# A change to a kernel

A Trainium2 kernel in raw Bass. Each change is traced through the code before it is run; then its result is given, and at the end why.

## The inputs

From the reference program:

~~~python
D_MODEL = 1024
BATCH = 1
SEQ = 512
DEPTH = 2
HEAD_DIM = 64
N_HEADS = D_MODEL // HEAD_DIM
N_MIXERS = 4
GROUP_HEADS = N_HEADS // N_MIXERS
GROUP_WIDTH = GROUP_HEADS * HEAD_DIM
D_FF = 4 * D_MODEL
NORM_EPS = 1e-6
Q_BLOCK = 128
NEG_INF = -1e30
FORCE = 1e30
TINY = 1e-30
N_BUCKETS = 32
MAX_DISTANCE = 128
N_BIAS_HEADS = 3 * GROUP_HEADS
MOBA_BLOCK = 256
MOBA_TOPK = 3
MOBA_Q_CHUNK = 64
NSA_KV_DIM = HEAD_DIM
CMP_LEN = 32
CMP_STRIDE = 16
CMP_HIDDEN = 256
SLC_LEN = 64
SLC_TOPN = 4
WINDOW = 512
DIFF_HALF = HEAD_DIM // 2
SPLIT_SIZES = ((GROUP_WIDTH,) * 3
               + (GROUP_WIDTH,) * 3
               + (GROUP_WIDTH,)
               + (NSA_KV_DIM,) * 6
               + (3 * GROUP_HEADS,)
               + (GROUP_WIDTH,) * 3)
D_IN = sum(SPLIT_SIZES)
D_FF_2 = 2816
D_POOL = 256
POOL_WINDOWS = (2, 4, 8, 16)
POOL_GROUP = D_POOL // len(POOL_WINDOWS)
D_CONV = 256
CONV_WIDTH = 3
NA_HEADS = 8
NA_HEAD_DIM = 64
D_NA = NA_HEADS * NA_HEAD_DIM
def setup_inputs(seed=0):
    out = dict(first_inputs(seed))
    for name, value in second_inputs(seed + 1).items():
        if name != "x":
            out[name + "_2"] = value
    return out
def setup_inputs(seed=0):
    import zlib
    import numpy as np
    out = dict(_drawn_inputs(seed))
    spreads = {}
    factors = {'cmp_pos_k': 23.094,
     'cmp_pos_v': 3.044,
     'diff_lambda': 15.2,
     'pool_scale_2': 3.249,
     'rpb_2': 64.0}
    for name, (base, spread) in spreads.items():
        noise = np.random.default_rng([zlib.crc32(name.encode()), seed]).standard_normal(out[name].shape)
        drawn = base * np.exp(spread * noise) if base else spread * noise
        out[name] = jnp.asarray(drawn.astype(out[name].dtype))
    for name, factor in factors.items():
        out[name] = (out[name] * factor).astype(out[name].dtype)
    return out
~~~

## The kernel

This version passes the check below. Parts that the changes do not touch are left out, as marked.

~~~python
import math
from collections import namedtuple
from contextlib import ExitStack
import numpy as np
import concourse.bass as bass
from concourse import mybir
ALU = mybir.AluOpType
ACT = mybir.ActivationFunctionType
AX = mybir.AxisListType
F32 = mybir.dt.float32
F32R = mybir.dt.float32r
P = 128
# ... lines 13 to 17 left out
HEAD = 64
HEADS = 4
GROUP = HEADS * HEAD
PAIRS = HEADS // 2
# ... lines 22 to 33 left out
DIFF_HALF = HEAD // 2
# ... lines 35 to 39 left out
NA_COLS = 16
# ... lines 41 to 45 left out
NA_KEYS = [n * P for _, n in NA_TILES]
# ... lines 47 to 58 left out
R_ATT, R_OUT = 8, NC // SLOTS
# ... lines 60 to 78 left out
GP_OUT2 = GP_NA + NA_PIECES // 2
GP_FFN2 = GP_OUT2 + NC // 2
GPS2 = GP_FFN2 + GP_FFN
GP_B2 = GP_SETUP + DEPTH * GPS1
SPLITS1, SPLITS2 = 1, 4
SPLIT_B2 = DEPTH * SPLITS1 + 1
ST_ATT, ST_MLP = range(2)
STAGES1 = 2
ST_FINAL = 1 + DEPTH * STAGES1
ST_B2 = ST_FINAL + 1
ST_FFN1, ST_NA, ST_OUT2, ST_FFN2 = range(4)
STAGES2 = 4
ST_END = ST_B2 + DEPTH * STAGES2
NA_UNITS = NA_PAIRS * NT
NA_STEPS = NA_UNITS + 2
NA_ORDER = ["v0", "q0", "k0"]
for _p in range(1, NA_PAIRS):
    NA_ORDER += [f"v{_p}", f"q{_p}", f"k{_p}", ("s0", "s1", "s4")[_p - 1]]
NA_ORDER += ["s6", "s5", "s7", "s2", "s3"]
NA_AT = {name: n for n, name in enumerate(NA_ORDER)}
assert len(NA_ORDER) == NA_PIECES
OUT2_ORDER = (4, 5, 6, 7, 2, 3, 0, 1)
STATS = 8
GATE_LOW = 32
A_ORDER = ("c s w g p0 p1 C0 C1 v0 C2 C3 q0 C4 C5 k0 C6 C7 v1 "
           "q1 k1 v2 q2 k2 v3 q3 k3 v4 q4 k4 v5 q5 k5").split()
A_AT = {name: n for n, name in enumerate(A_ORDER)}
A_BANK = {name: n for n, name in enumerate(name for name in A_ORDER if name[0] != "C")}
assert len(A_ORDER) == R_ATT * SLOTS
STREAM = A_ORDER[A_AT["k2"]:]
Unit = namedtuple("Unit", "kind stage pair t part")
UNITS = [Unit("nsa", pair, pair, t, branch) for pair in range(PAIRS) for branch in range(2) for t in range(NT)]
UNITS += [Unit("stick", 2 + pair, pair, t, 0) for pair in range(PAIRS) for t in range(NT)]
UNITS += [Unit("diff", 4 + pair, pair, t, hh) for pair in range(PAIRS) for t in range(NT) for hh in range(2)]
UNITS += [Unit("moba", 6 + pair, pair, t, 0) for pair in range(PAIRS) for t in range(NT)]
N_UNITS = len(UNITS)
N_STEPS = N_UNITS + 3
STAGES_A = 8
FIRST = [min(u for u, x in enumerate(UNITS) if x.stage == stage) for stage in range(STAGES_A)]
LAST = [max(u for u, x in enumerate(UNITS) if x.stage == stage) for stage in range(STAGES_A)]
CHUNK = [4, 5, 0, 1, 6, 7, 2, 3]
def group_of(u):
    return UNITS[u].stage, UNITS[u].part if UNITS[u].kind == "nsa" else 0
GROUP_START = [max(v for v in range(u + 1) if v == 0 or group_of(v - 1) != group_of(v)) for u in range(N_UNITS)]
ENDS_GROUP = [u == N_UNITS - 1 or group_of(u) != group_of(u + 1) for u in range(N_UNITS)]
DIFFS = range(FIRST[4], LAST[5] + 1)
QUADS = range(DIFFS.start + 2, DIFFS.stop, 2)
def with_first_of_quad(u):
    return u - 1 in QUADS
QUADS_IN_OUTP = (FIRST[4] + 4, FIRST[5] + 4, FIRST[5] + 6)
def opens_pair(u):
    return u not in DIFFS and UNITS[u].t == 0
# ... lines 131 to 136 stand in the diff
def ring_slot(u):
    if u < STICKS.start:
        return u % RING
    if u in STICKS:
        return (u - STICKS.start) % 2
    return (3, 0, 1, 2)[(u - STICKS.stop) % RING]
def logits_slot(u):
    return (RING, 2, 3)[(u - STICKS.start) % 3]
SLOT_OF = [ring_slot(u) for u in range(N_UNITS)]
READ_BY = [logits_slot(u) if u in STICKS else SLOT_OF[u] for u in range(N_UNITS)]
HELD_BY = [max([v for v in range(u) if READ_BY[v] == READ_BY[u]], default=None) for u in range(N_UNITS)]
SUMS_HELD_BY = [max([v for v in range(u) if v not in STICKS and SLOT_OF[v] == SLOT_OF[u]], default=None)
                if u in STICKS[0:2] else None for u in range(N_UNITS)]
def spread_over(counts, first):
    return [first + i for i, n in enumerate(counts) for _ in range(n)]
LEAD = 2
FILL_STEP = spread_over((LEAD + 2, 2, 2, 2, 2, 2, 0, 2, 2, 2, 0, 3, 2, 2, 0, 3,
                         3, 4, 4, 4, 3, 4, 3, 4, 4, 4, 2, 2, 2, 2, 2, 2, 1), 0)
assert len(FILL_STEP) == NC * len(STREAM)
PIECE_STEP = {name: FILL_STEP[NC * n + NC - 1] for n, name in enumerate(STREAM)}
MIX_ORDER = CHUNK
OUT_A, OUT_B = 4, 4
assert OUT_A + OUT_B == NC
OUT_STEP = spread_over((2, 0, 2, 2, 2, 2, 2, 2, 2, 1, 2, 2, 2, 1, 2, 2, 2, 2), 33)
assert len(OUT_STEP) == OUT_A * NC
def closes_piece(y):
    return (y + 1) % NC == 0
HIGH_STEP = [31, 31, 31, 32, 39, 47, 47]
LOW_STEP = [31, 32, 32, 33, 40, 47, 48]
MAPS1 = NORMS1 = TRS1 = 2 * N_UNITS
def columns(**widths):
    at, out = 0, {}
    for name, w in widths.items():
        out[name] = (at, at + w)
        at += w
    return out, at
CONST, CONST_W = columns(ident=P, ones=P, neg_rows=12, head_ones=P, strict=SEQ, cover=N_SLC, past=NT * N_SLC,
                         force=NT * N_SLC, earlier=N_SLC * N_SLC, inv_count=2 * SEQ, mask_inner=NA_REACH, mask_first=NA_EDGE, mask_last=NA_EDGE)
PAR1, PAR1_W = columns(norm_attn=NC, norm_mlp=NC, final_norm=NC, pos=CMP_LEN, subln=1, lam_init=2,
                       lam=4 * DIFF_HALF, w2k=2 * HEAD, w2v=2 * HEAD)
PAR2, PAR2_W = columns(ln_g=3 * NC, ln_b=3 * NC, pool_scale=2, conv=6, pool_w=2 * HEAD)
def emit(nc, x_in, weights, const_in, bucket_in, par1_in, par2_in, table_in, rpb_in, out):
    with ExitStack() as ctx:
        def sb(name, shape, dtype=F32):
            return ctx.enter_context(nc.sbuf_tensor(name, shape, dtype))
        def sem(name):
            return ctx.enter_context(nc.semaphore(name))
        bias_rows = nc.dram_tensor("bias_rows", (12, SEQ + P), F32, kind="Internal").ap()
        bias_scratch = nc.dram_tensor("bias_scratch", (12, P, SEQ + P), F32, kind="Internal").ap()
        xT = sb("xT", [P, NC, SEQ])
        with ExitStack() as mixed_ctx:
            scaledH = mixed_ctx.enter_context(nc.sbuf_tensor("scaledH", [P, NC, SEQ], F32R))
# ... lines 189 to 235 left out
        ring = cut(2 * RING * SEQ).rearrange("p (b s) -> p b s", b=2 * RING)
        score, prob = ring[:, 0:2, :], ring[:, 2:2 * RING, :]
# ... lines 238 to 269 left out
        logits = {2: ring[:, 4:6, :], 3: ring[:, 6:8, :], RING: pair_bias[:, :, 0:SEQ]}
        def logits_of(u):
            return logits[logits_slot(u)]
        def weights_of(u):
            if u in STICKS:
                return logits_of(u)
            return ring[:, 2 * SLOT_OF[u]:2 * SLOT_OF[u] + 2, :]
# ... lines 277 to 279 left out
            return rows[:, 0, :], rows[:, 1, :], v_nat_odd
        def tiles_of(unit):
            return (unit.t + 1) * P
        bucket = side[:, 4:6, :].rearrange("p b s -> p (b s)")[0:N_BUCKETS + 1, 0:SEQ + P]
        vec = turned1[0:12, 0:SEQ + P]
        squares = space[:, 16:16 + NC, :]
        evac = space[:, 24:26, :]
        raw = space[:, 26:28, :]
        chunk_squares = space[:, 28:30, :]
        stat = rows[:, 1, :]
        square_sum, variance = space[:, 30, :], space[:, 31, :]
        last_square = space[:, 30, :]
        place2 = [0]
        def bit(n):
            place2[0] += n
            assert place2[0] <= 1024
            return small[:, place2[0] - n:place2[0]]
        negmax, denom, recip = bit(STATS), bit(STATS), bit(STATS)
        lam2, lam_pair, lam_eps, lam_tmp, subln = bit(2), bit(2), bit(1), bit(2), bit(1)
        lam_scale, lam_one = lam_pair[:, 0:1], lam_pair[:, 1:2]
        gates = bit(NT * 12).rearrange("p (t g) -> p t g", t=NT)
        over_gates = bit(NT * 12).rearrange("p (t g) -> p t g", t=NT)
        lam_over = bit(2)
        kc_diag = bit(2 * CMP_PAD)
        imp = bit(NT * N_SLC).rearrange("p (t j) -> p t j", t=NT)
        rank = bit(NT * N_SLC).rearrange("p (t j) -> p t j", t=NT)
        sel_neg = bit(NT * N_SLC).rearrange("p (t j) -> p t j", t=NT)
        cmax, csum = bit(NT * HEADS), bit(NT * HEADS)
        eps_norm, eps_ln, one_col = bit(1), bit(1), bit(1)
        lam_prod = bit(2 * DIFF_HALF)
        gx = bit(4 * CMP_PAD).rearrange("p (g n) -> p g n", g=4)
        gt = bit(4 * CMP_PAD).rearrange("p (g n) -> p g n", g=4)
        h1v = sb("h1v", [P, 2, HEADS, CMP_PAD])
        vc_diag = sb("vc_diag", [P, GROUP])
        beats = score[:, 0, :].rearrange("p (b n) -> p b n", b=2)
        share = sb("share", [P, P], F32R)
        tab33 = sb("tab33", [N_BUCKETS + 1, 12])
        def bank(name):
            return ctx.enter_context(nc.psum_tensor(name, [P, SEQ], F32))
        acc = [bank("acc0"), bank("acc1")]
        scp = [bank("score0"), bank("score1")]
        trp = [bank("trans0"), bank("trans1")]
        outp, spare = bank("outp"), bank("spare")
        def quad_banks(u):
            return [*scp, trp[1], outp if u in QUADS_IN_OUTP else spare]
        def score_bank(u, b):
            return quad_banks(u - 1)[2 + b] if with_first_of_quad(u) else scp[b]
        w_loaded = [sem(f"w_loaded{s}") for s in range(SLOTS)]
        pieces_done, half_streamed = sem("pieces_done"), sem("half_streamed")
        evacuated = [sem("evacuated0"), sem("evacuated1")]
        const_rest = sem("const_rest")
        const_loaded, table_loaded = sem("const_loaded"), sem("table_loaded")
# ... lines 332 to 337 stand in the diff
        plain_hi_read, plain_lo_read = sem("plain_hi_read"), sem("plain_lo_read")
        x_stat_ready = sem("x_stat_ready")
        last_squared, next_rounded = sem("last_squared"), sem("next_rounded")
        centre_summed, centre_ready, centre_out, first_centred = (
            sem("centre_summed"), sem("centre_ready"), sem("centre_out"), sem("first_centred"))
        squares_added, half_added, tail_squared, mean_squared, var_ready = (
            sem("squares_added"), sem("half_added"), sem("tail_squared"), sem("mean_squared"), sem("var_ready"))
        hid_ready, relu_ready = sem("hid_ready"), sem("relu_ready")
        bias_stored = [sem(f"bias_stored{n}") for n in range(3)]
        rows_stored, t5_loaded, stored = sem("rows_stored"), sem("t5_loaded"), sem("stored")
        pe_end, act_end, dve_end, pool_end = sem("pe_end"), sem("act_end"), sem("dve_end"), sem("pool_end")
        x_turned, vec_ready, vec_copied, tab_set = (sem("x_turned"), sem("vec_ready"), sem("vec_copied"),
                                                            sem("tab_set"))
        scaled_hi, scaled_lo, out_done = sem("scaled_hi"), sem("scaled_lo"), sem("out_done")
        squared, summed, rstd_ready = sem("squared"), sem("summed"), sem("rstd_ready")
        chunk_squared, square_added = sem("chunk_squared"), sem("square_added")
        stat_ready, ln_stat_ready = sem("stat_ready"), sem("ln_stat_ready")
        ln_summed, ln_squared, ln_var, ln_rstd, ln_scaled = (
            sem("ln_summed"), sem("ln_squared"), sem("ln_var"), sem("ln_rstd"), sem("ln_scaled"))
        lam_dots, lam_exps = sem("lam_dots"), sem("lam_exps")
        v_ready = sem("v_ready")
        v_turned, v_copied = sem("v_turned"), sem("v_copied")
        bias_loaded = [None if a is None else sem(f"bias_loaded{n}") for n, a in enumerate(stage_bias)]
        bias_ready = sem("bias_ready")
        scores_ready, biased, exped, normed = sem("scores_ready"), sem("biased"), sem("exped"), sem("normed")
        sel_done, sel_ready = sem("sel_done"), sem("sel_ready")
        transposed, pt_ready, pv_done = sem("transposed"), sem("pt_ready"), sem("pv_done")
        sb_sums, sb_arg, stage_read = sem("sb_sums"), sem("sb_arg"), sem("stage_read")
        df_sq, df_sum, df_rstd, df_done = sem("df_sq"), sem("df_sum"), sem("df_rstd"), sem("df_done")
        mix_hi, mix_lo = sem("mix_hi"), sem("mix_lo")
        hid_out, hid_turned, low_cleared = sem("hid_out"), sem("hid_turned"), sem("low_cleared")
        ns_turned, ns_keys, blocks_ready, hid_sq, hid_poly, hid_exp, gelu_ready = (
            sem("ns_turned"), sem("ns_keys"), sem("blocks_ready"), sem("hid_sq"),
            sem("hid_poly"), sem("hid_exp"), sem("gelu_ready"))
        cmp_kv, cmp_copied, cmp_scores, cmp_shift, cmp_exp, pc_ready, pc_turned, pc_copied, imp_ready = (
            sem("cmp_kv"), sem("cmp_copied"), sem("cmp_scores"), sem("cmp_shift"), sem("cmp_exp"),
            sem("pc_ready"), sem("pc_turned"), sem("pc_copied"), sem("imp_ready"))
        gate_exp, gate_folded = sem("gate_exp"), sem("gate_folded")
        silu_ready = sem("silu_ready")
        pooled, pool_mm = sem("pooled"), sem("pool_mm")
        pair_read, gated = sem("pair_read"), sem("gated")
        out_turned, out_copied = sem("out_turned"), [sem(f"out_copied{n}") for n in range(3)]
        out_ready = sem("out_ready")
        def big_pad(n, wide):
            return big[:, n * wide:(n + 1) * wide]
        block = ctx.enter_context(nc.Block())
        def settle(eng, *waits):
            waits = [(s, eng.compute_val(value)) for s, value in waits]
            eng.wait_ge(const_loaded, 16)
            for s, value in waits:
                eng.wait_ge(s, value)
# ... lines 389 to 408 left out
        def _(sp):
            first = CONST["neg_rows"][1]
            sp.dma_start(const[:, 0:first], const_in[:, 0:first]).then_inc(const_loaded, 16)
            def piece(offset, width, slot, split):
                if split is not None:
                    sp.wait_ge(split_done, split)
                sp.dma_start(wraw[:, slot, 0:width], bass.AP(weights.tensor, offset, [[width, P], [1, width]])
# ... lines 416 to 463 left out
        def _(pe):
# ... lines 465 to 609 left out
            def attention(layer):
# ... lines 611 to 724 left out
                def quad(u):
                    pair, t = UNITS[u].pair, UNITS[u].t
                    width = tiles_of(UNITS[u])
                    q, k, _ = cores[UNITS[u].stage - 2]
                    if u == FIRST[UNITS[u].stage]:
# ... lines 730 to 733 left out
                    if u in QUADS_IN_OUTP:
                        pe.wait_ge(stage_read, layer * STAGES_A + UNITS[u - 2].stage)
                    else:
                        pe.wait_ge(v_copied, layer * 6 + (6 if u > PIECE_STEP["v5"] + 2 else 5))
                    for n, bank in enumerate(quad_banks(u)):
                        rows_of = slice(DIFF_HALF * n, DIFF_HALF * (n + 1))
                        pe.matmul(bank[:, 0:width], q[rows_of, t * P:(t + 1) * P], k[rows_of, 0:width],
# ... lines 741 to 749 left out
                def first_scores(u):
                    x = UNITS[u]
# ... lines 752 to 756 left out
                    if x.kind != "nsa" and u == FIRST[x.stage]:
# ... lines 758 to 766 left out
                def product(u, b):
                    x = UNITS[u]
                    if x.kind == "nsa":
                        q, k, rows_of = side[:, 4 + x.pair, :], side[:, 1 + x.part, :], slice(HEAD * b, HEAD * (b + 1))
                    else:
                        q, k, _ = cores[x.stage - 2]
                        first = HEAD * x.part + DIFF_HALF * b if x.kind == "diff" else HEAD * b
                        rows_of = slice(first, first + (DIFF_HALF if x.kind == "diff" else HEAD))
                    pe.matmul(scp[b][:, score_cols(u)], q[rows_of, x.t * P:(x.t + 1) * P], k[rows_of, 0:tiles_of(x)],
                              start=True, stop=True).then_inc(scores_ready, 1)
                def turn(u):
                    x = UNITS[u]
# ... lines 779 to 782 left out
                    for b in range(1 if x.kind == "diff" else 2):
                        pe.wait_ge(normed, at + (2 * u + 2 if x.kind == "diff" else 2 * u + b + 1))
# ... lines 785 to 787 left out
                        mm.then_inc(transposed, 2 if x.kind == "diff" else 1)
                def values(u):
                    x, start = UNITS[u], GROUP_START[u]
                    if start == FIRST[x.stage]:
                        if x.kind != "nsa":
# ... lines 793 to 796 left out
                    opens, closes = x.kind != "nsa" or x.part == 0, x.kind != "nsa" or x.part == 1
                    if x.kind == "nsa" and x.part == 0:
# ... lines 799 to 803 left out
                    for j in range(NT):
                        for hh in range(2):
                            if x.kind == "nsa":
# ... lines 807 to 813 left out
                def out_group(d, order, first_block, first_piece, m):
                    pe.wait_ge(evacuated[m % 2], gp + m // 2)
                    for n, k in enumerate(order):
                        block = first_block + n
                        index = R_ATT * SLOTS + first_piece + block // NC
                        if block % NC == 0 or n == 0:
                            pe.wait_ge(split_done, done + (index + 1))
                        if d == 0:
                            pe.wait_ge(mix_lo, layer * NC + (MIX_ORDER.index(k) + 1))
                        w = slice(block % NC * P, (block % NC + 1) * P)
                        mm = three(acc[m % 2][:, :], index % SLOTS, w, k, n == 0, n == len(order) - 1)
# ... lines 825 to 835 left out
                for i in range(N_STEPS):
                    if i < N_UNITS:
# ... lines 838 to 847 left out
                    if 2 <= i < N_UNITS + 2:
# ... lines 849 to 884 left out
            def neighbourhood(layer):
# ... lines 886 to 901 left out
                def turn(u):
                    n = NA_TILES[u % NT][1]
                    for hh in range(2):
                        pe.wait_ge(normed, nb + (2 * u + hh + 1))
# ... lines 906 to 1037 left out
        def _(act):
            def copy(to, src, scale=1.0):
                return act.activation(to, src, ACT.Copy, scale=scale)
            def power(rs, src, scale, eps, n_ready):
                act.activation(rs, src, ACT.Ln, scale=scale, bias=eps)
                act.drain()
                act.activation(rs, rs, ACT.Exp, scale=-0.5).then_inc(n_ready, 1)
# ... lines 1045 to 1084 left out
            def layer_norm(m, at, which, rounds):
                act.wait_ge(ln_summed, m + 1)
                for half in halves:
                    act.activation(variance[:, half], scp[0][:, half], ACT.Square, scale=1.0 / D_MODEL
# ... lines 1089 to 1117 left out
            def attention(layer):
# ... lines 1119 to 1125 left out
                def out_of(name):
                    m = A_BANK[name]
                    act.wait_ge(pieces_done, done + (A_AT[name] + 1))
                    scale = 1.0
                    if name[0] == "v":
                        to = vT
                    elif name[0] in "qk":
                        core = int(name[1])
                        to = cores[core]["qk".index(name[0])]
                        if name[0] == "q":
                            scale = (DIFF_HALF if core in (2, 3) else HEAD) ** -0.5
                    elif name[0] == "p":
                        to, scale = side[:, 4 + int(name[1]), :], HEAD ** -0.5
                    else:
                        to = side[:, "cswg".index(name), :]
                    src = trp[m % 2] if name in "wg" else acc[m % 2]
                    copy(to, src[:, :], scale).then_inc(evacuated[m % 2], 1)
# ... lines 1143 to 1165 left out
                act.activation(gates, outp[:, :].rearrange("p (t g) -> p t g", t=NT)[:, :, 0:12], ACT.Exp,
                               scale=-1.0).then_inc(gate_exp, 1)
# ... lines 1168 to 1182 left out
                         scp[1][:, 0:2 * HEAD].rearrange("p (h k n) -> p h k n", h=2, k=2)[:, :, kv, :])
                act.drain()
                act.activation(gt[:, :, 0:N_CMP], gx[:, :, 0:N_CMP], ACT.Square).then_inc(hid_sq, 1)
                act.wait_ge(hid_poly, layer + 1)
                act.activation(gt[:, :, 0:N_CMP], gt[:, :, 0:N_CMP], ACT.Exp,
                               scale=-2.0 * math.sqrt(2.0 / math.pi)).then_inc(hid_exp, 1)
                out_of("q1")
                high_for(A_AT["q1"])
                act.wait_ge(cmp_kv, layer + 1)
                for half in range(2):
                    rows_of = slice(HEAD * half, HEAD * (half + 1))
                    copy(kc_diag[rows_of, CMP_PAD * half:CMP_PAD * half + N_CMP], scp[0][rows_of, 0:N_CMP])
                for h in range(HEADS):
                    to = slice(h * CMP_PAD, (h + 1) * CMP_PAD)
                    copy(vc_diag[to, h * HEAD:(h + 1) * HEAD], scp[1][to, 0:HEAD])
                act.drain().then_inc(cmp_copied, 1)
                out_of("k1")
                high_for(A_AT["k1"])
                values_by_key(1)
                act.wait_ge(cmp_shift, layer + 1)
                act.activation(pc[:, :, :, 0:N_CMP].rearrange("p t h n -> p (t h) n"),
                               pcg[:, :, :, 0:N_CMP].rearrange("p t h n -> p (t h) n"), ACT.Exp
                               ).then_inc(cmp_exp, 1)
                out_of("v2")
                high_for(A_AT["v2"])
                act.wait_ge(pc_turned, layer * 2 + 1)
                copy(pcT, trp[1][:, :]).then_inc(pc_copied, 1)
                act.wait_ge(imp_ready, layer + 1)
                act.wait_ge(pc_turned, layer * 2 + 2)
                copy(pcT, trp[0][:, :]).then_inc(pc_copied, 1)
                out_of("q2")
                high_for(A_AT["q2"])
                load_stage_bias(1)
                def exponential(u):
                    x, pb = UNITS[u], 2 * SLOT_OF[u]
                    width = tiles_of(x)
                    if x.kind == "stick":
                        if SUMS_HELD_BY[u] is not None:
                            act.wait_ge(transposed, at + 2 * (SUMS_HELD_BY[u] + 1))
                        act.wait_ge(biased, at + (2 * u + 2))
                        t = ring[:, pb:pb + 2, 0:width]
                        act.activation(t, logits_of(u)[:, :, 0:width], ACT.Abs)
                        act.drain()
                        act.activation(t, t, ACT.Exp, scale=-1.0)
                        act.drain()
                        act.activation(t, t, ACT.Ln, bias=one_col).then_inc(exped, 2)
                        return
                    for b in range(2):
                        m = (2 * u + b) % STATS
                        act.wait_ge(biased, at + (2 * u + b + 1))
                        a = ring[:, pb + b, 0:width]
# ... lines 1234 to 1239 stand in the diff
                    act.activation(t, t, ACT.Exp).then_inc(normed, 2)
                def turned_out(u):
                    x = UNITS[u]
                    if 0 < u == GROUP_START[u]:
                        act.wait_ge(pv_done, at + 2 * u)
                    for b in range(1 if x.kind == "diff" else 2):
                        act.wait_ge(transposed, at + (2 * u + 2 if x.kind == "diff" else 2 * u + b + 1))
                        copy(turned_tile(x.part if x.kind == "diff" else b, x.t, 0, x.t + 1), by_key(trp[b], x.t + 1)
                             ).then_inc(pt_ready, 2 if x.kind == "diff" else 1)
                def mix_high(n):
                    k = MIX_ORDER[n]
                    if n == 0:
                        act.wait_ge(half_streamed, layer + 1)
                    elif n == OUT_A:
                        act.wait_ge(pieces_done, done + R_ATT * SLOTS)
                    if k in (6, 7):
                        act.wait_ge(df_done, layer * PAIRS + (k - 5))
                    else:
                        act.wait_ge(stage_read, layer * STAGES_A + (CHUNK.index(k) + 1))
                    copy(opH[:, k, :], mixT[:, k, :]).then_inc(mix_hi, 1)
                for i in range(N_STEPS):
# ... lines 1261 to 1266 stand in the diff
                        turned_out(i - 2)
                    for name in closed:
                        high_for(A_AT[name])
                    if 1 <= i <= N_UNITS and UNITS[i - 1].kind == "stick":
                        stick_weights(i - 1)
                    for core in range(2, 6):
                        if i == PIECE_STEP.get(f"v{core}", -2) + 3:
                            values_by_key(core)
                    for stage, step in ((4, 17), (5, 25), (6, 33), (7, 41)):
                        if i == step:
                            act.wait_ge(bias_stored[2 if stage < 6 else 0], 16 * HEADS)
                            load_stage_bias(stage)
                    if i == 4:
                        act.wait_ge(lam_dots, layer + 1)
                        act.activation(lam2, lam_tmp, ACT.Exp).then_inc(lam_exps, 1)
                    for pair in range(PAIRS):
                        if i == LAST[4 + pair] + 4:
                            act.wait_ge(stage_read, layer * STAGES_A + (5 + pair))
                            act.activation(rows[:, 0, :], mixT[:, 6 + pair, :], ACT.Square).then_inc(df_sq, 1)
                        if i == LAST[4 + pair] + 6:
                            act.wait_ge(df_sum, layer * PAIRS + pair + 1)
                            power(rows[:, 1, :], spare[:, :], 1.0 / HEAD, lam_eps, df_rstd)
                    for n, step in enumerate(HIGH_STEP):
                        if i == step:
                            mix_high(n)
                    for y, step in enumerate(OUT_STEP):
                        if i == step + 1 and closes_piece(y):
                            high_for(R_ATT * SLOTS + y // NC)
                mix_high(NC - 1)
                for y, step in enumerate(OUT_STEP):
                    if step + 1 >= N_STEPS and closes_piece(y):
                        high_for(R_ATT * SLOTS + y // NC)
                gps = layer * GPS1 + (GP_SETUP + 12 + NC // 2)
                for k in range(NC):
                    settle(act, (evacuated[k % 2], gps + (k // 2 + 1)))
                    act.activation(scaledH[:, k, :], xT[:, k, :], ACT.Copy, scale=p1("norm_mlp")[:, k:k + 1]
                                   ).then_inc(scaled_hi, 1)
                    if k >= 3:
                        settle(act, (square_added, layer * (NC - 1) + (k - 2)))
                    act.activation(stat if k == 0 else chunk_squares[:, k % 2, :], xT[:, k, :], ACT.Square
                                   ).then_inc(chunk_squared, 1)
                    if (k + 1) * OUT_B // NC > k * OUT_B // NC:
                        high_for(R_ATT * SLOTS + OUT_A + k * OUT_B // NC)
                finish(act, act_end)
            def neighbourhood(layer):
                mb = layer * (2 * NA_UNITS) + DEPTH * MAPS1
                tb = layer * (2 * NA_UNITS) + DEPTH * TRS1
                def out_of(n):
                    name = NA_ORDER[n]
                    act.wait_ge(pieces_done, layer * (ROUNDS2 * SLOTS) + ((ROUND_B2 + ROUND_NA) * SLOTS + n + 1))
                    q, kk, _ = na_qkv(int(name[1]))
# ... lines 1318 to 1332 left out
                def exponential(u):
                    width = NA_KEYS[u % NT]
                    for hh in range(2):
# ... lines 1336 to 1339 left out
                        act.activation(prob[:, m % 4, 0:width], score[:, hh, 0:width], ACT.Exp,
                                       bias=negmax[:, m % STATS:m % STATS + 1], scale=-1.0,
                                       accum_out=denom[:, m % STATS:m % STATS + 1]).then_inc(exped, 1)
# ... lines 1343 to 1365 left out
                for i in range(2):
                    act.wait_ge(pool_mm, layer * 2 + i + 1)
                    act.activation(mixT[:, i, :], scp[i][:, :], ACT.Copy, scale=p2("pool_scale")[:, i:i + 1])
# ... lines 1369 to 1390 left out
            def plain_high(k):
                act.activation(opH[:, k, :], xT[:, k, :], ACT.Copy, scale=p1("norm_attn")[:, k:k + 1]
# ... lines 1393 to 1476 left out
        def _(dve):
# ... lines 1478 to 1521 left out
            def add_centred(rounds, m, scale):
                def add_last():
                    dve.wait_ge(pieces_done, rounds * SLOTS + NC)
                    for half, added in zip(halves, (half_added, evacuated[1])):
                        x, out_sum = xT[:, NC - 1, half], acc[(NC - 1) % 2][:, half]
                        if scale is None:
                            ins = dve.tensor_tensor(x, out_sum, x, ALU.add)
                        else:
                            ins = dve.scalar_tensor_tensor(x, x, scale, out_sum, ALU.mult, ALU.add)
                        ins.then_inc(added, 1)
                for d in range(NC):
# ... lines 1533 to 1538 left out
                    add_tile(rounds, d // SLOTS, d % SLOTS, scale)
                    if d == 2:
                        dve.drain()
                        dve.wait_ge(centre_out, m + 1)
                        for k in range(2):
                            ins = dve.tensor_tensor(xT[:, k, :], scp[1][:, :], xT[:, k, :], ALU.add)
                        ins.then_inc(first_centred, 1)
# ... lines 1546 to 1556 left out
            def layer_norm(m, which, at):
# ... lines 1558 to 1561 left out
                def scale(k, cols):
# ... lines 1563 to 1574 left out
                for n, half in enumerate(halves):
                    dve.wait_ge(ln_rstd, 2 * m + (n + 1))
                    scale(0, half)
                for k in range(1, NC):
                    if ahead == 2:
                        scale(k, slice(0, SEQ))
# ... lines 1581 to 1583 left out
                    if ahead == 3:
                        scale(k, slice(0, SEQ))
# ... lines 1586 to 1602 left out
            def attention(layer):
# ... lines 1604 to 1649 left out
                dve.reciprocal(gates, over_gates)
# ... lines 1651 to 1663 left out
                dve.reciprocal(g, g)
# ... lines 1665 to 1692 left out
                dve.reciprocal(csum, csum)
# ... lines 1694 to 1722 left out
                split_for(A_AT["q2"])
                def add_bias(u):
                    x = UNITS[u]
                    width = tiles_of(x)
                    for b in range(2):
                        m = (2 * u + b) % STATS
                        waits = [(scores_ready, at + (2 * u + b + (3 if opens_pair(u) else 1)))]
                        if x.kind == "stick":
                            if HELD_BY[u] is not None:
                                waits.append((transposed, at + 2 * (HELD_BY[u] + 1)))
                            settle(dve, *waits)
                            dve.tensor_tensor(logits_of(u)[:, b, 0:width], scp[b][:, score_cols(u)],
                                              c("strict")[:, SEQ - width:SEQ], ALU.add).then_inc(biased, 1)
                            continue
                        if x.kind == "nsa" and x.part == 0:
                            waits.append((sel_ready, layer * (2 * PAIRS * NT) + (2 * (x.pair * NT + x.t) + b + 1)))
                            bias = sel_bias[:, b, 0:width]
                        else:
                            bias = t5_cols(stage_bias[x.stage], x.part if x.kind == "diff" else b, x.t)
                            if u == FIRST[x.stage] or x.kind == "nsa" and x.t == 0:
                                waits.append((bias_loaded[x.stage], layer * 16 + 16))
                        if HELD_BY[u] is not None:
                            waits.append((transposed, at + 2 * (HELD_BY[u] + 1)))
                        settle(dve, *waits)
                        dve.tensor_tensor_reduce(ring[:, 2 * SLOT_OF[u] + b, 0:width], score_bank(u, b)[:, score_cols(u)], bias, -1.0, 3e38,
                                                 ALU.add, ALU.min, negmax[:, m:m + 1]).then_inc(biased, 1)
                def weigh(u):
                    x, pb = UNITS[u], 2 * SLOT_OF[u]
                    width = tiles_of(x)
                    dve.wait_ge(exped, at + (2 * u + 2))
                    if x.kind == "stick":
                        t = ring[:, pb:pb + 2, 0:width]
                        z = logits_of(u)[:, :, 0:width]
                        dve.scalar_tensor_tensor(t, z, 0.0, t, ALU.max, ALU.add)
                        dve.drain()
                        for hh in range(2):
                            a = ring[:, pb + hh, 0:width]
                            dve.tensor_tensor_scan(a[:, ::-1], one_row[:, 0:width], a[:, ::-1], 0.0,
                                                   ALU.mult, ALU.subtract)
                        dve.drain()
                        dve.tensor_tensor(z, t, z, ALU.add).then_inc(sb_arg, 1)
                        return
                    if u == STICKS.stop:
                        dve.wait_ge(normed, at + 2 * STICKS.stop)
                    m = (2 * u) % STATS
                    col = slice(m, m + 2)
                    first = (1 + x.part) * HEADS + x.pair * 2
                    if x.kind == "moba":
                        dve.tensor_scalar(denom[:, col], denom[:, col], TINY, None, ALU.max)
                    else:
                        dve.scalar_tensor_tensor(denom[:, col], denom[:, col], TINY,
# ... lines 1774 to 1780 stand in the diff
                        dve.tensor_scalar(two, two, recip[:, m + 1:m + 2], None, ALU.mult)
                        dve.drain()
# ... lines 1783 to 1791 stand in the diff
                                      ).then_inc(stage_read, 1)
                def lam_products():
                    lv = p1("lam").rearrange("p (a b d) -> p a b d", a=2, b=2)
                    dve.tensor_tensor(lam_prod.rearrange("p (a d) -> p a d", a=2), lv[:, :, 0, :], lv[:, :, 1, :], ALU.mult)
                    dve.drain()
                    dve.tensor_reduce(lam_tmp, lam_prod.rearrange("p (a d) -> p a d", a=2), AX.X, ALU.add
                                      ).then_inc(lam_dots, 1)
                def lam_factors():
                    dve.wait_ge(lam_exps, layer + 1)
                    dve.scalar_tensor_tensor(lam_one, lam2[:, 0:1], p1("lam_init")[:, 0:1], lam2[:, 1:2], ALU.add,
                                             ALU.subtract)
                    dve.drain()
                    dve.scalar_tensor_tensor(lam_scale, lam_one, -1.0, lam_one, ALU.mult, ALU.max)
                    dve.drain()
                    dve.tensor_scalar(lam_scale, lam_scale, 1.0, None, ALU.max)
                    dve.drain()
                    dve.reciprocal(lam_scale, lam_scale)
                    dve.drain()
                    dve.tensor_tensor(lam_one, lam_one, lam_scale, ALU.mult)
                    dve.drain()
                    dve.reciprocal(lam_over, lam_pair)
                    dve.tensor_scalar(lam_eps, lam_scale, lam_scale, NORM_EPS, ALU.mult, ALU.mult)
                    dve.tensor_tensor(subln, p1("subln"), p1("lam_init")[:, 1:2], ALU.mult)
                def mix_low(n):
                    k = MIX_ORDER[n]
                    dve.wait_ge(mix_hi, layer * NC + (n + 1))
                    dve.tensor_tensor(opL[:, k, :], mixT[:, k, :], opH[:, k, :].bitcast(F32), ALU.subtract
                                      ).then_inc(mix_lo, 1)
                def add_group(group):
                    m, d = 24 + group, group % NC
                    if d % 2 == 0:
                        dve.wait_ge(out_done, layer * NC + (group // 2 + 1))
                    else:
                        dve.wait_ge(pieces_done, layer * (ROUNDS1 * SLOTS) + R_ATT * SLOTS + (group // 2 + 1))
                    dve.tensor_tensor(xT[:, d, :], acc[m % 2][:, :], xT[:, d, :], ALU.add).then_inc(evacuated[m % 2], 1)
                def scaled_low(k):
                    settle(dve, (scaled_hi, layer * NC + (k + 1)))
                    dve.scalar_tensor_tensor(scaledL[:, k, :], xT[:, k, :], p1("norm_mlp")[:, k:k + 1],
                                             scaledH[:, k, :].bitcast(F32), ALU.mult, ALU.subtract
                                             ).then_inc(scaled_lo, 1)
                for i in range(N_STEPS):
                    if i < N_UNITS:
                        add_bias(i)
                    if 1 <= i <= N_UNITS:
                        weigh(i - 1)
                    if i == FIRST[2] - 1:
                        dve.memset(one_row, 1.0)
                    if i == 2:
                        lam_products()
                    if i == 5:
                        lam_factors()
# ... lines 1843 to 1878 left out
            def neighbourhood(layer):
# ... lines 1880 to 1887 left out
                def add_bias(u):
# ... lines 1889 to 1892 left out
                    for hh in range(2):
# ... lines 1894 to 1902 left out
                        dve.tensor_tensor_reduce(to, src, bias[:, hh, :, 0:n].rearrange("p r k -> p k r"), -1.0, 3e38,
                                                 ALU.add, ALU.min, negmax[:, m % STATS:m % STATS + 1]
                                                 ).then_inc(biased, 1)
                def normalise(u):
                    m = 2 * u
                    col = slice(m % STATS, m % STATS + 2)
                    dve.wait_ge(exped, mb + (m + 2))
                    dve.tensor_scalar(denom[:, col], denom[:, col], TINY, None, ALU.max)
                    dve.drain()
                    dve.reciprocal(recip[:, col], denom[:, col])
                    dve.drain()
                    for hh in range(2):
                        a = prob[:, (m + hh) % 4, 0:NA_KEYS[u % NT]]
                        dve.tensor_scalar(a, a, recip[:, (m + hh) % STATS:(m + hh) % STATS + 1], None, ALU.mult
                                          ).then_inc(normed, 1)
# ... lines 1918 to 1958 left out
            def add_tile(rounds, r, j, scale):
# ... lines 1960 to 1962 left out
                if scale is None:
                    ins = dve.tensor_tensor(x, acc[j % 2][:, :], x, ALU.add)
                else:
                    ins = dve.scalar_tensor_tensor(x, x, scale, acc[j % 2][:, :], ALU.mult, ALU.add)
                ins.then_inc(evacuated[j % 2], 1)
            def add_out(rounds, scale=None):
                with dve.Fori(0, R_OUT) as r:
                    for j in range(SLOTS):
                        add_tile(rounds, r, j, scale)
# ... lines 1972 to 2082 left out
        def _(pool):
# ... lines 2084 to 2140 left out
            for layer in range(DEPTH):
# ... lines 2142 to 2152 left out
                for u, x in enumerate(UNITS):
                    if x.kind != "nsa" or x.part == 1:
                        continue
                    width = tiles_of(x)
                    before = max([v for v in range(u) if UNITS[v].part == 0], default=None)
                    for hh in range(2):
# ... lines 2159 to 2164 left out
                        pool.tensor_tensor(
                            sel_bias[:, hh, 0:width].rearrange("p (j k) -> p j k", k=SLC_LEN),
                            stage_bias[x.stage][:, hh, SEQ - width:SEQ].rearrange("p (j k) -> p j k", k=SLC_LEN),
                            sel_neg[:, x.t, 0:width // SLC_LEN].unsqueeze(2).to_broadcast([P, width // SLC_LEN, SLC_LEN]),
# ... lines 2169 to 2247 left out
def _pieces(inputs):
# ... lines 2249 to 2254 left out
    at = np.concatenate([[0], np.cumsum(sizes)]).tolist()
    for l in range(DEPTH):
# ... lines 2257 to 2264 left out
        for name in A_ORDER:
# ... lines 2266 to 2270 left out
            elif name in ("c", "s", "w"):
                put(cols(7 + 2 * "csw".index(name), 0))
            elif name == "g":
                put(gate_cols)
            else:
                first = (0, 14, 3)[n // 2]
                put(cols(first + "qkv".index(name[0]), n % 2))
# ... lines 2278 to 2287 left out
    for l in range(DEPTH):
# ... lines 2289 to 2300 left out
        for name in NA_ORDER:
            n = int(name[1])
            lo = n * P if name[0] == "s" else heads + "qkv".index(name[0]) * NA_HEADS * HEAD + n * P
# ... lines 2304 to 2309 left out
def _parameters(g):
# ... lines 2311 to 2317 left out
    for l in range(DEPTH):
# ... lines 2319 to 2333 left out
        row, col = np.arange(P) // NA_COLS, np.arange(P) % NA_COLS
        at = (RPB_PAD - 1 + (np.arange(NA_HEADS) * RPB_H * RPB_W)[None, :, None, None]
              + ((GRID_H - 1 - row)[:, None, None, None] + np.arange(GRID_H)[None, None, :, None]) * RPB_W
              - col[:, None, None, None] + np.arange(NA_REACH)[None, None, None, :])
# ... lines 2338 to 2341 left out
def kernel(**inputs):
# ... lines 2343 to 2361 left out
    args = [nc.dram_tensor(n, a.shape, mybir.dt.from_np(a.dtype), kind="ExternalInput").ap() for n, a in arrays.items()]
    out = nc.dram_tensor("out_x", (SEQ, D_MODEL), F32, kind="ExternalOutput").ap()
# ... lines 2364 to 2366 left out
~~~

## The check

Each version is built for the chip and then run in the instruction-level simulator with its race detector on. The run must end, and the outputs must be finite and agree with the reference within bounds. A version can fail by a data race, a semaphore race, a deadlock, NaN or inf, wrong values, a read of memory that it has not written, or a refusal by the build. The simulator fills memory that was never written with NaN and refuses most reads of bytes that still belong to an earlier tile. The race detector takes semaphore waits and drains, with what follows from them, as order. Queue order serves between TensorE's matmuls and transposes, except in the row-tile case below; on another engine it does not order a compute instruction's write after an earlier compute instruction's read, whatever the distance. It also counts as data races, when nothing orders them, two engines on one PSUM bank and 32-partition quadrant, reads included; two matmuls from different row tiles of one tiling mode into one bank and quadrant; and two Pool instructions in which different Q7 cores both read or both write the same 16 partitions, the cores being counted from each operand's start partition. A wait on an engine's compute instruction covers its earlier compute instructions. Most reads of SBUF or PSUM bytes last written under another tensor's name are refused, padding included.

## Change 1, to the kernel above

~~~diff
--- before.py
+++ after.py
@@ -131,6 +131,7 @@
 def score_cols(u):
     first = P if u not in DIFFS and UNITS[u].t == 1 else 0
     return slice(first, first + (UNITS[u].t + 1) * P)
+ROUTED = [u for u in range(N_UNITS) if UNITS[u].kind in ("nsa", "moba")]
 TURNED = 13 * P
 STICKS = range(FIRST[2], LAST[3] + 1)
 RING = 4
@@ -332,6 +333,7 @@
         x_loaded = [sem(f"x_loaded{t}") for t in range(NT)]
         par_loaded, rpb_loaded = sem("par_loaded"), sem("rpb_loaded")
         split_done, high_done = sem("split_done"), sem("high_done")
+        inverted = sem("inverted")
         op_raw, op_hi, op_lo = sem("op_raw"), sem("op_hi"), sem("op_lo")
         plain_hi, plain_lo = sem("plain_hi"), sem("plain_lo")
         gate_scaled, block_sums, blocks_rounded = sem("gate_scaled"), sem("block_sums"), sem("blocks_rounded")
@@ -1234,6 +1236,12 @@
                         act.activation(a, a, ACT.Exp, bias=negmax[:, m:m + 1], scale=-1.0,
                                        accum_out=denom[:, m:m + 1]
                                        ).then_inc(exped, 1)
+                def second_scaled(u):
+                    m = (2 * u + 1) % STATS
+                    a = ring[:, 2 * SLOT_OF[u] + 1, 0:tiles_of(UNITS[u])]
+                    act.wait_ge(inverted, layer * len(ROUTED) + (ROUTED.index(u) + 1))
+                    act.wait_ge(normed, at + (2 * u + 1))
+                    act.activation(a, a, ACT.Copy, scale=recip[:, m:m + 1]).then_inc(normed, 1)
                 def stick_weights(u):
                     t = logits_of(u)[:, :, 0:tiles_of(UNITS[u])]
                     act.wait_ge(sb_arg, layer * (PAIRS * NT) + (u - FIRST[2] + 1))
@@ -1261,6 +1269,8 @@
                     if i < N_UNITS:
                         exponential(i)
                     closed = [name for name in STREAM if i == PIECE_STEP[name] + 1]
+                    if i - 1 in ROUTED:
+                        second_scaled(i - 1)
                     for name in closed:
                         out_of(name)
                     if 2 <= i < N_UNITS + 2:
@@ -1774,7 +1784,9 @@
                                                  lam_over if x.kind == "diff" else over_gates[:, x.t, first:first + 2],
                                                  ALU.max, ALU.mult)
                     dve.drain()
-                    dve.reciprocal(recip[:, col], denom[:, col])
+                    ins = dve.reciprocal(recip[:, col], denom[:, col])
+                    if x.kind != "diff":
+                        ins.then_inc(inverted, 1)
                     dve.drain()
                     if x.kind == "diff":
                         one, two = ring[:, pb, 0:width], ring[:, pb + 1, 0:width]
@@ -1783,9 +1795,8 @@
                         dve.scalar_tensor_tensor(one, one, recip[:, m:m + 1], two, ALU.mult, ALU.subtract
                                                  ).then_inc(normed, 2)
                         return
-                    for b in range(2):
-                        a = ring[:, pb + b, 0:width]
-                        dve.tensor_scalar(a, a, recip[:, m + b:m + b + 1], None, ALU.mult).then_inc(normed, 1)
+                    a = ring[:, pb, 0:width]
+                    dve.tensor_scalar(a, a, recip[:, m:m + 1], None, ALU.mult).then_inc(normed, 1)
                 def heads_of(stage):
                     dve.wait_ge(pv_done, at + 2 * (LAST[stage] + 1))
                     dve.tensor_scalar(mixT[:, CHUNK[stage], :], outp[:, :], 1.0, None, ALU.mult
~~~

### Trace

1. Hunks in order.
- `ROUTED` lists the nsa and moba units. With NT = 4 and PAIRS = 2, nsa is 0..15, stick 16..23, diff 24..39 and moba 40..47, so `len(ROUTED)` is 24.
- A new semaphore `inverted`.
- On ScalarE, `second_scaled(u)` waits on `inverted` and `normed`, scales `ring[:, 2*SLOT_OF[u]+1, ...]` in place by `recip[:, m:m+1]`, and increments `normed` by 1.
- The ScalarE loop calls it for i-1, after `exponential(i)` and before `out_of` and `turned_out(i-2)`.
- On VectorE, `weigh` puts an increment of `inverted` on the reciprocal of non-diff units.
- On VectorE, the two-head scaling becomes head 0 only, with one increment of `normed`.

2. Does `inverted` count right? Stick units return from `weigh` before the reciprocal and diff units are excluded, so 24 increments come per layer. Unit 0 of layer 0 waits for 1, unit 15 for 16, unit 40 for 17, unit 47 for 24; layer 1 starts at 25. VectorE alone increments it, in order. The counts agree.

3. Is the operand legal? An ACTIVATE takes a `[P,1]` pointer scale, and the Trainium skill's ScalarE page lists scale as an immediate or a per-partition pointer. The passing code scales by `p1("norm_mlp")[:, k:k + 1]` with the same function. `m = (2u+1) % 8` is the column that VectorE wrote: for u = 3, col is 6:8 and m is 7; for u = 4, col is 0:2 and m is 1. The reciprocal's completion increment makes it visible to ScalarE.

4. Does the in-place write follow its own exponential? ScalarE wrote `a` in `exponential(u)` with an increment of `exped`. VectorE's `weigh(u)` waits `exped` at 2u+2 before the reciprocal that raises `inverted`, and ScalarE waits for that. The chain closes through the other engine.

5. Can it deadlock? At ScalarE step i, `exponential(i)` needs `biased` of i, from VectorE's `add_bias(i)`, which stands before `weigh(i - 1)` in the same step. `second_scaled(i-1)` needs `weigh(i-1)`, which needs `exped` of i-1 from the previous step. `turned_out(i-2)` needs the transpose of i-2, whose second scaling came one step earlier. At step 16, `exponential(16)` additionally waits for `transposed` through unit 12 (slot 0), which is old. No cycle appears in printed lines.

6. Now the shared counter `normed`. Previously, for nsa units VectorE made both increments. Now the total is VectorE's count plus ScalarE's. TensorE's `turn(u)` waits `normed >= at + 2u + b + 1`. Question: can b = 1 of unit v be met without `second_scaled(v)`?
Take v = 4, layer 0, `at` taken as 0. After units 0..3, normed is 8. VectorE `weigh(4)` makes it 9. ScalarE should make it 10, and TensorE's second wait in `turn(4)` is for 10. The alternative increment is VectorE's from `weigh(5)`, so its own gates matter.

7. Gates of VectorE's step 6, which holds `add_bias(6)` and then `weigh(5)`:
- `add_bias(6)` waits `scores_ready`, and `transposed` at 2*(HELD_BY[6]+1). HELD_BY[6] is 2, so this covers unit 2.
- Unit 6 is nsa part 1 (units 4..7), t = 2, so no selection wait.
- `weigh(5)` waits `exped >= 12`. ScalarE raises this in `exponential(5)` at its step 5.

ScalarE's step 5 has `exponential(i)` first and `second_scaled(i - 1)`, that is unit 4, afterwards. So `exped` 12 does not cover the scaling of unit 4. A wait on an engine's compute instruction covers its earlier compute instructions, not later ones.

8. Does TensorE supply the missing order through `scores_ready`? Its step i has `if i < N_UNITS:` first and the block `if 2 <= i < N_UNITS + 2:` after. The bodies are left out; other engines work on unit i-2 there (`turned_out(i - 2)`), and the transpose of unit 4 would belong to step 6. The scores of unit 6 belong to the first block of step 6 or earlier, ahead of that turn. The newest turn ahead of them is unit 3, whose wait is for 8. Nothing there requires unit 4's ScalarE increment.

9. Therefore `weigh(5)` may reach its tensor_scalar and raise `normed` while `second_scaled(4)` has not completed. The value goes 9 to 10 by VectorE's increment for unit 5, and TensorE's wait for 10 passes, unless a left-out wait in `turn` holds it back. Without such a wait, it can be met by either of two unordered increments. TensorE would then transpose head 1 of unit 4 while ScalarE may still be scaling those bytes. ScalarE's path to its scaling has only waits on `inverted` and on `normed >= 9`, and neither restrains VectorE.

10. Is it an edge case? For v = 0, `weigh(1)` waits `exped >= 4` from `exponential(1)`, which precedes `second_scaled(0)`. VectorE's `exped` wait has the same pattern at v = 0..14 and in moba at 40..46, but unseen waits may order the scaling for any of them. For v = 15 the next increment is ScalarE's own in `stick_weights(16)`, later on its queue, so no rival. For v = 47 none follows in the layer.

11. Other waits on `normed`. ScalarE's `normed >= 2u+1` is exact: the increment that could stand in, VectorE's from `weigh(u + 1)`, waits for `exponential(u + 1)`, which ScalarE issues after `second_scaled(u - 1)`, so it follows ScalarE's earlier increments. TensorE's b = 0 wait is exact too, since ScalarE cannot run ahead of VectorE. The line `dve.wait_ge(normed, at + 2 * STICKS.stop)` in `weigh` orders VectorE behind ScalarE's increments at the stick-to-diff handover; no such line stands between routed units.

12. Reuse of `recip` and the ring slot. VectorE mostly overwrites them four units later, after `add_bias(u+4)` waits `transposed` of u. That would be ordered if TensorE's b = 1 wait proved the scaling, so step 9 weakens this as well. It is a consequence, not a separate fault.

13. Weighing. Counts, operand and progress hold. The fault is that `normed` has two incrementing engines with no order from ScalarE's increment for v to VectorE's for v+1. It holds on every schedule as a missing order, whatever the actual timing. The data race on the ring tile follows from the same gap but only through the ambiguous wait, so the semaphore race is met first. Wrong values would need an actual overtaking. The forecast is a semaphore race on `normed`, with a data race as the nearest alternative.

Verdict before the run: it fails with a semaphore race (chance of passing: 5 in 100).

### Result

The version failed with a semaphore race.

~~~text
SemaphoreRace: DVE (I-16526) increments semaphore 188:normed from 2 to 3 and is not ordered after PE (I-1496)'s wait for it >= 2, which can be met by Activation (I-13197) (incremented it to 2) and also by this update: on hardware the wait may pass after either.
~~~

## Trying a fix

Steps 6 to 10 of the trace found this. In the message, PE's wait for `normed` >= 2 is `turn(0)` at b = 1, Activation's increment to 2 is `second_scaled(0)`, and DVE's from 2 to 3 is `weigh(1)`. VectorE must wait for `at + 2 * u` before its increment.

~~~diff
--- before.py
+++ after.py
@@ -1797,4 +1797,5 @@
                         return
                     a = ring[:, pb, 0:width]
+                    dve.wait_ge(normed, at + 2 * u)
                     dve.tensor_scalar(a, a, recip[:, m:m + 1], None, ALU.mult).then_inc(normed, 1)
                 def heads_of(stage):
~~~

Every routed VectorE increment now follows both increments of the unit before, so the value 2u+2 can come only from `second_scaled(u)`. The wait also orders later writes of `recip`. It closes no cycle: `second_scaled(u - 1)` needs only the previous `weigh` and stands right after `exponential(u)`, which `weigh(u)` awaits already. No count changes. The remaining risk is a wait or an operand's use in left-out lines; a pass is likely. Chance of passing: 90 in 100.

The patched version passed the check.

The run confirms that VectorE's wait orders its increments and that no other fault shows; the patched version was not run on a chip. It cures the fault and keeps the split. It gives up the overlap of VectorE's head 0 scaling for unit u with ScalarE's head 1 scaling for u-1. At units 0 (layer 0) and 40 the wait adds nothing. A semaphore of ScalarE's own, awaited in `turn`, is another place.

## Why change 1 failed

The rule is the race detector's: a wait is safe only if an increment it did not count cannot stand in for one it counted, as when it is ordered after the wait or after the increments it counted. In the original kernel VectorE made both increments of a routed unit in program order.

A chip could be harmed (not run): TensorE could transpose head 1 before or during its scaling. The Trainium skill's architecture overview calls unsynchronised access to the same memory a real hazard.

The trace in hindsight. Steps 6 to 9 argued it on unit 4, where a left-out wait of `turn` on `pt_ready` orders the scaling; step 10 names the pattern at unit 0 that the message shows.

Step 12 is false of `recip`, and of the slots that are reused four units later, where it says "so step 9 weakens this as well". Before `add_bias(u+4)`, VectorE has passed `weigh(u+2)`, whose `exped` wait covers `exponential(u+2)`. ScalarE issues that after `second_scaled(u)`, so the scaling is ordered before that reuse. For u = 4 the wait is `exped >= 14`.

Step 12's "four units later" is also false for the ring slots of units 14 and 15. `add_bias(17)` and `add_bias(18)` write them three units later, since `logits_slot` gives slots 2 and 3 to units 17 and 18. Before `add_bias(17)`, the newest `exped` wait is that of `weigh(15)`. It covers `exponential(15)`, which ScalarE issues before `second_scaled(14)`. For unit 14 the printed lines leave the order to `transposed`; the added wait in `weigh(15)` supplies that order too. For unit 15, TensorE's wait has no rival, as step 10 says.

Step 8 rests on left-out TensorE bodies; the message confirms its conclusion for unit 0. The data race named in step 13 follows only from the ambiguous wait, and the wait in the patched version removes it.

To carry over. When one of a unit's two increments of a counting semaphore moves to another engine, check whether the remaining engine can make the next unit's increment first. A wait on the other engine's earlier instruction, here `exponential(u)` ahead of `second_scaled(u-1)`, does not cover the moved one.
